# Program-order pinning of the ScalarE copies that cut weights and layer-0 rotary halves into high and low parts

A Trainium2 kernel in Tile, reviewed for correctness before it was run.

## The reference

~~~python
import math
import jax, jax.numpy as jnp
from jax import lax
import numpy as np
D_MODEL = 1024
BATCH = 1
SEQ = 1024
DEPTH = 2
N_MIXERS = 4
ROPE_THETA = 500000.0
Q_BLOCK = 128
LN_EPS = 1e-5
RMS_EPS = 1e-6
MAX_POS_OFFSET = 4096
DIFF_HEADS = 8
DIFF_HEAD_DIM = 64
FOX_HEADS = 16
FOX_HEAD_DIM = 64
MLA_HEADS = 16
MLA_NOPE = 64
MLA_ROPE = 32
MLA_V = 64
MLA_Q_RANK = 384
MLA_KV_RANK = 256
MOBA_HEADS = 16
MOBA_HEAD_DIM = 64
MOBA_BLOCK = 256
MOBA_TOPK = 3
MOBA_Q_CHUNK = 32
PARTIAL_ROT = 64 // 4
D_FF = 2816
CONV_WIDTH = 3
DEEPNORM_ALPHA = (2 * DEPTH) ** 0.25
DEEPNORM_BETA = (8 * DEPTH) ** -0.25
kernel_name = 'hybrid_interleaved_diff_fox_mla_moba_convffn'
def _n_uses(m):
    return len(range(m, DEPTH, N_MIXERS))
def diff_lambda_init(layer):
    return 0.8 - 0.6 * math.exp(-0.3 * layer)
def layer_norm(x, g, b):
    xf = x.astype(jnp.float32)
    mu = xf.mean(-1, keepdims=True)
    var = jnp.square(xf - mu).mean(-1, keepdims=True)
    y = (xf - mu) * lax.rsqrt(var + LN_EPS) * g.astype(jnp.float32) + b.astype(jnp.float32)
    return y.astype(x.dtype)
def rms_norm(x, g):
    xf = x.astype(jnp.float32)
    y = xf * lax.rsqrt(jnp.mean(xf * xf, -1, keepdims=True) + RMS_EPS) * g.astype(jnp.float32)
    return y.astype(x.dtype)
def rotary_angles(positions, rot_dim):
    inv_freq = ROPE_THETA ** (-jnp.arange(0, rot_dim, 2, dtype=jnp.float32) / rot_dim)
    ang = positions.astype(jnp.float32)[..., None] * inv_freq
    return jnp.cos(ang), jnp.sin(ang)
def apply_rotary(x, cos, sin, rot_dim):
    expand = (1,) * (x.ndim - 3)
    cos = cos.reshape(cos.shape[:2] + expand + cos.shape[-1:])
    sin = sin.reshape(sin.shape[:2] + expand + sin.shape[-1:])
    half = rot_dim // 2
    xr = x[..., :rot_dim].astype(jnp.float32)
    x1, x2 = xr[..., :half], xr[..., half:]
    rot = jnp.concatenate([x1 * cos - x2 * sin, x2 * cos + x1 * sin], -1).astype(x.dtype)
    return jnp.concatenate([rot, x[..., rot_dim:]], -1)
def causal_mask(q_start, q_len, k_len):
    q_idx = q_start + jnp.arange(q_len)
    k_idx = jnp.arange(k_len)
    return k_idx[None, :] <= q_idx[:, None]
def masked_softmax(scores, mask):
    s = jnp.where(mask, scores.astype(jnp.float32), -jnp.inf)
    return jax.nn.softmax(s, axis=-1)
def sweep_query_blocks(block_fn, seq, block):
    starts = jnp.arange(seq // block) * block
    out = lax.map(block_fn, starts)
    n, b, blk, f = out.shape
    return out.transpose(1, 0, 2, 3).reshape(b, n * blk, f)
def diff_attention(x, cos, sin, w_qkv, lam_q1, lam_k1, lam_q2, lam_k2, subln_g, w_o, lambda_init):
    B, S, _ = x.shape
    H, d = DIFF_HEADS, DIFF_HEAD_DIM
    q, k, v = jnp.split(x @ w_qkv, 3, axis=-1)
    q = apply_rotary(q.reshape(B, S, H, 2, d), cos, sin, PARTIAL_ROT).transpose(0, 2, 3, 1, 4)
    k = apply_rotary(k.reshape(B, S, H, 2, d), cos, sin, PARTIAL_ROT).transpose(0, 2, 3, 1, 4)
    v = v.reshape(B, S, H, 2 * d).transpose(0, 2, 1, 3)
    f32 = jnp.float32
    lam = (jnp.exp(jnp.sum(lam_q1.astype(f32) * lam_k1.astype(f32)))
           - jnp.exp(jnp.sum(lam_q2.astype(f32) * lam_k2.astype(f32))) + lambda_init)
    scale = d ** -0.5
    def block(start):
        qb = lax.dynamic_slice_in_dim(q, start, Q_BLOCK, axis=3)
        s = jnp.einsum('bhcqd,bhckd->bhcqk', qb, k) * scale
        p = masked_softmax(s, causal_mask(start, Q_BLOCK, S))
        a = (p[:, :, 0] - lam * p[:, :, 1]).astype(v.dtype)
        o = jnp.einsum('bhqk,bhkd->bqhd', a, v)
        o = rms_norm(o, subln_g) * (1.0 - lambda_init)
        return o.reshape(B, Q_BLOCK, H * 2 * d)
    return sweep_query_blocks(block, S, Q_BLOCK) @ w_o
def forgetting_attention(x, w_in, b_f, w_o):
    B, S, _ = x.shape
    H, d = FOX_HEADS, FOX_HEAD_DIM
    q, k, v, f_logit = jnp.split(x @ w_in, [H * d, 2 * H * d, 3 * H * d], axis=-1)
    q = q.reshape(B, S, H, d).transpose(0, 2, 1, 3)
    k = k.reshape(B, S, H, d).transpose(0, 2, 1, 3)
    v = v.reshape(B, S, H, d).transpose(0, 2, 1, 3)
    log_f = jax.nn.log_sigmoid((f_logit + b_f).astype(jnp.float32))
    c = jnp.cumsum(log_f, axis=1).transpose(0, 2, 1)
    scale = d ** -0.5
    def block(start):
        qb = lax.dynamic_slice_in_dim(q, start, Q_BLOCK, axis=2)
        cb = lax.dynamic_slice_in_dim(c, start, Q_BLOCK, axis=2)
        s = (jnp.einsum('bhqd,bhkd->bhqk', qb, k).astype(jnp.float32) * scale
             + cb[..., :, None] - c[..., None, :])
        p = masked_softmax(s, causal_mask(start, Q_BLOCK, S)).astype(v.dtype)
        o = jnp.einsum('bhqk,bhkd->bqhd', p, v)
        return o.reshape(B, Q_BLOCK, H * d)
    return sweep_query_blocks(block, S, Q_BLOCK) @ w_o
def latent_attention(x, cos, sin, w_down, q_norm_g, kv_norm_g, w_uq, w_ukv, w_o):
    B, S, _ = x.shape
    H = MLA_HEADS
    c_q, c_kv, k_rope = jnp.split(x @ w_down, [MLA_Q_RANK, MLA_Q_RANK + MLA_KV_RANK], axis=-1)
    c_q = rms_norm(c_q, q_norm_g)
    c_kv = rms_norm(c_kv, kv_norm_g)
    q = (c_q @ w_uq).reshape(B, S, H, MLA_NOPE + MLA_ROPE)
    q_nope = q[..., :MLA_NOPE].transpose(0, 2, 1, 3)
    q_rope = apply_rotary(q[..., MLA_NOPE:], cos, sin, MLA_ROPE).transpose(0, 2, 1, 3)
    kv = (c_kv @ w_ukv).reshape(B, S, H, MLA_NOPE + MLA_V)
    k_nope = kv[..., :MLA_NOPE].transpose(0, 2, 1, 3)
    v = kv[..., MLA_NOPE:].transpose(0, 2, 1, 3)
    k_rope = apply_rotary(k_rope, cos, sin, MLA_ROPE)
    scale = (MLA_NOPE + MLA_ROPE) ** -0.5
    def block(start):
        qn = lax.dynamic_slice_in_dim(q_nope, start, Q_BLOCK, axis=2)
        qr = lax.dynamic_slice_in_dim(q_rope, start, Q_BLOCK, axis=2)
        s = (jnp.einsum('bhqd,bhkd->bhqk', qn, k_nope)
             + jnp.einsum('bhqr,bkr->bhqk', qr, k_rope)) * scale
        p = masked_softmax(s, causal_mask(start, Q_BLOCK, S)).astype(v.dtype)
        o = jnp.einsum('bhqk,bhkd->bqhd', p, v)
        return o.reshape(B, Q_BLOCK, H * MLA_V)
    return sweep_query_blocks(block, S, Q_BLOCK) @ w_o
def moba_attention(x, cos, sin, w_qkv, w_o):
    B, S, _ = x.shape
    H, d, BS, QC = MOBA_HEADS, MOBA_HEAD_DIM, MOBA_BLOCK, MOBA_Q_CHUNK
    q, k, v = jnp.split(x @ w_qkv, 3, axis=-1)
    q = apply_rotary(q.reshape(B, S, H, d), cos, sin, PARTIAL_ROT).transpose(0, 2, 1, 3)
    k = apply_rotary(k.reshape(B, S, H, d), cos, sin, PARTIAL_ROT).transpose(0, 2, 1, 3)
    v = v.reshape(B, S, H, d).transpose(0, 2, 1, 3)
    nb = -(-S // BS)
    pad = nb * BS - S
    k_blocks = jnp.pad(k, ((0, 0), (0, 0), (0, pad), (0, 0))).reshape(B, H, nb, BS, d)
    v_blocks = jnp.pad(v, ((0, 0), (0, 0), (0, pad), (0, 0))).reshape(B, H, nb, BS, d)
    k_mean = k_blocks.astype(jnp.float32).mean(axis=3).astype(k.dtype)
    topk = min(MOBA_TOPK, max(nb - 1, 1))
    bidx = jnp.arange(B)[:, None, None, None]
    hidx = jnp.arange(H)[None, :, None, None]
    scale = d ** -0.5
    def chunk(start):
        qc = lax.dynamic_slice_in_dim(q, start, QC, axis=2)
        cur = start // BS
        gate = jnp.einsum('bhqd,bhnd->bhqn', qc, k_mean).astype(jnp.float32)
        gate = jnp.where(jnp.arange(nb) < cur, gate, -jnp.inf)
        _, idx = lax.top_k(gate, topk)
        sel_ok = idx < cur
        k_sel = k_blocks[bidx, hidx, idx]
        v_sel = v_blocks[bidx, hidx, idx]
        s_sel = jnp.einsum('bhqd,bhqnkd->bhqnk', qc, k_sel).reshape(B, H, QC, topk * BS)
        k_own = lax.dynamic_index_in_dim(k_blocks, cur, axis=2, keepdims=False)
        v_own = lax.dynamic_index_in_dim(v_blocks, cur, axis=2, keepdims=False)
        s_own = jnp.einsum('bhqd,bhkd->bhqk', qc, k_own)
        own_mask = (cur * BS + jnp.arange(BS))[None, :] <= (start + jnp.arange(QC))[:, None]
        s = jnp.concatenate([s_sel, s_own], -1) * scale
        mask = jnp.concatenate([jnp.repeat(sel_ok, BS, axis=-1),
                                jnp.broadcast_to(own_mask, (B, H, QC, BS))], -1)
        p = masked_softmax(s, mask).astype(v.dtype)
        p_sel = p[..., :topk * BS].reshape(B, H, QC, topk, BS)
        o = (jnp.einsum('bhqnk,bhqnkd->bqhd', p_sel, v_sel)
             + jnp.einsum('bhqk,bhkd->bqhd', p[..., topk * BS:], v_own))
        return o.reshape(B, QC, H * d)
    return sweep_query_blocks(chunk, S, QC) @ w_o
def conv_ffn(x, w_in, conv_w, conv_b, w_out):
    gate, up = jnp.split(x @ w_in, 2, axis=-1)
    gate = lax.conv_general_dilated(
        gate, conv_w[:, None, :], window_strides=(1,), padding=[(CONV_WIDTH - 1, 0)],
        dimension_numbers=('NWC', 'WIO', 'NWC'), feature_group_count=D_FF) + conv_b
    return (jax.nn.silu(gate) * up) @ w_out
def setup_inputs(seed: int = 0) -> dict:
    key = jax.random.key(seed)
    keys = iter(jax.random.split(key, 32))
    f32 = jnp.float32
    def normal(shape, std):
        return std * jax.random.normal(next(keys), shape, f32)
    def gain(shape):
        return 1.0 + normal(shape, 0.02)
    n_diff, n_fox, n_mla, n_moba = [_n_uses(m) for m in range(N_MIXERS)]
    D = D_MODEL
    beta = DEEPNORM_BETA
    x = normal((BATCH, SEQ, D), 1.0)
    offset = jax.random.randint(next(keys), (BATCH, 1), 0, MAX_POS_OFFSET, dtype=jnp.int32)
    positions = jnp.arange(SEQ, dtype=jnp.int32)[None, :] + offset
    diff_w = DIFF_HEADS * 2 * DIFF_HEAD_DIM
    fox_w = FOX_HEADS * FOX_HEAD_DIM
    moba_w = MOBA_HEADS * MOBA_HEAD_DIM
    return {
        'x': x,
        'positions': positions,
        'diff_w_qkv': normal((n_diff, D, 3 * diff_w), D ** -0.5),
        'diff_lambda_q1': normal((n_diff, DIFF_HEAD_DIM), 0.1),
        'diff_lambda_k1': normal((n_diff, DIFF_HEAD_DIM), 0.1),
        'diff_lambda_q2': normal((n_diff, DIFF_HEAD_DIM), 0.1),
        'diff_lambda_k2': normal((n_diff, DIFF_HEAD_DIM), 0.1),
        'diff_subln_g': gain((n_diff, 2 * DIFF_HEAD_DIM)),
        'diff_w_o': normal((n_diff, diff_w, D), beta * diff_w ** -0.5),
        'fox_w_in': normal((n_fox, D, 3 * fox_w + FOX_HEADS), D ** -0.5),
        'fox_b_f': jax.random.uniform(next(keys), (n_fox, FOX_HEADS), f32, 1.0, 5.0),
        'fox_w_o': normal((n_fox, fox_w, D), beta * fox_w ** -0.5),
        'mla_w_down': normal((n_mla, D, MLA_Q_RANK + MLA_KV_RANK + MLA_ROPE), D ** -0.5),
        'mla_q_norm_g': gain((n_mla, MLA_Q_RANK)),
        'mla_kv_norm_g': gain((n_mla, MLA_KV_RANK)),
        'mla_w_uq': normal((n_mla, MLA_Q_RANK, MLA_HEADS * (MLA_NOPE + MLA_ROPE)), MLA_Q_RANK ** -0.5),
        'mla_w_ukv': normal((n_mla, MLA_KV_RANK, MLA_HEADS * (MLA_NOPE + MLA_V)), MLA_KV_RANK ** -0.5),
        'mla_w_o': normal((n_mla, MLA_HEADS * MLA_V, D), beta * (MLA_HEADS * MLA_V) ** -0.5),
        'moba_w_qkv': normal((n_moba, D, 3 * moba_w), D ** -0.5),
        'moba_w_o': normal((n_moba, moba_w, D), beta * moba_w ** -0.5),
        'ffn_w_in': normal((DEPTH, D, 2 * D_FF), D ** -0.5),
        'ffn_conv_w': normal((DEPTH, CONV_WIDTH, D_FF), CONV_WIDTH ** -0.5),
        'ffn_conv_b': normal((DEPTH, D_FF), 0.02),
        'ffn_w_out': normal((DEPTH, D_FF, D), beta * D_FF ** -0.5),
        'ln1_g': gain((DEPTH, D)),
        'ln1_b': normal((DEPTH, D), 0.02),
        'ln2_g': gain((DEPTH, D)),
        'ln2_b': normal((DEPTH, D), 0.02),
    }
def reference(x, positions, diff_w_qkv, diff_lambda_q1, diff_lambda_k1, diff_lambda_q2, diff_lambda_k2,
              diff_subln_g, diff_w_o, fox_w_in, fox_b_f, fox_w_o, mla_w_down, mla_q_norm_g, mla_kv_norm_g,
              mla_w_uq, mla_w_ukv, mla_w_o, moba_w_qkv, moba_w_o, ffn_w_in, ffn_conv_w, ffn_conv_b,
              ffn_w_out, ln1_g, ln1_b, ln2_g, ln2_b):
    cos_p, sin_p = rotary_angles(positions, PARTIAL_ROT)
    cos_m, sin_m = rotary_angles(positions, MLA_ROPE)
    h = x
    for i in range(DEPTH):
        m, u = i % N_MIXERS, i // N_MIXERS
        if m == 0:
            y = diff_attention(h, cos_p, sin_p, diff_w_qkv[u], diff_lambda_q1[u], diff_lambda_k1[u],
                               diff_lambda_q2[u], diff_lambda_k2[u], diff_subln_g[u], diff_w_o[u],
                               diff_lambda_init(i))
        elif m == 1:
            y = forgetting_attention(h, fox_w_in[u], fox_b_f[u], fox_w_o[u])
        elif m == 2:
            y = latent_attention(h, cos_m, sin_m, mla_w_down[u], mla_q_norm_g[u], mla_kv_norm_g[u],
                                 mla_w_uq[u], mla_w_ukv[u], mla_w_o[u])
        else:
            y = moba_attention(h, cos_p, sin_p, moba_w_qkv[u], moba_w_o[u])
        h = layer_norm(DEEPNORM_ALPHA * h + y, ln1_g[i], ln1_b[i])
        f = conv_ffn(h, ffn_w_in[i], ffn_conv_w[i], ffn_conv_b[i], ffn_w_out[i])
        h = layer_norm(DEEPNORM_ALPHA * h + f, ln2_g[i], ln2_b[i])
    return h
_drawn_inputs = setup_inputs
def setup_inputs(seed=0):
    import zlib
    import numpy as np
    out = dict(_drawn_inputs(seed))
    spreads = {}
    factors = {'diff_lambda_q1': 7.16,
     'diff_lambda_k1': 5.199,
     'diff_lambda_q2': 64.0,
     'diff_subln_g': 22.235,
     'ffn_conv_b': 8.0}
    for name, (base, spread) in spreads.items():
        noise = np.random.default_rng([zlib.crc32(name.encode()), seed]).standard_normal(out[name].shape)
        drawn = base * np.exp(spread * noise) if base else spread * noise
        out[name] = __import__('jax').numpy.asarray(drawn.astype(out[name].dtype))
    for name, factor in factors.items():
        out[name] = (out[name] * factor).astype(out[name].dtype)
    return out
~~~

## The kernel before

This version passed the check below.

Parts that the change does not touch are left out, as marked.

~~~python
import math
from contextlib import ExitStack
from functools import partial
import numpy as np
import concourse.bass as bass
from concourse import mybir
F32 = mybir.dt.float32
F32R = mybir.dt.float32r
BF16 = mybir.dt.bfloat16
I32 = mybir.dt.int32
AF = mybir.ActivationFunctionType
ALU = mybir.AluOpType
AX = mybir.AxisListType
PSUM = bass.MemoryType.PSUM
DRAM = bass.MemoryType.DRAM
P = 128
S = 1024
D = 1024
KT = D // P
NP = 8
FF = 2816
NF = FF // P
DH = 64
ALPHA = math.sqrt(2.0)
LN_EPS = 1e-5
RMS_EPS = 1e-6
LAM_INIT = 0.2
BIG = 3.0e38
ROPE_THETA = 500000.0
AHEAD = 6
EARLY = 8
D_EV, D_ROT, D_CUT, D_TV = 1, (9, 10), ((16, 16), (22, 24)), 1
W_CUT = 3
D_V = 5, 9
LAG, VLAG, W_C = 1, 0, 2
FL = 1
TR = ((0, 1), (2, 3, 4), (5, 6, 7), ())
PIN = 1
PSF, PSN, PN17 = (0,), 3, 0
PN1, PN2, PN3 = 256, 0, 256
PF = (0, 0, 0, 0)
S2, S3 = 1, 1
M7, G4 = 15, 5
T_ST, N_R, N_A = 2, 4, 6
X0_A, X0_B, X1 = 1, 2.5, 14
W_V, FRAC = 1, 0
POOL_SUMS = (1, 2, 5, 6, 7)
class Trunk:
    def __init__(self, ctx, tc, ins, out):
        self.tc, self.nc = tc, tc.nc
        self.i, self.out = ins, out
        pool = lambda **k: ctx.enter_context(tc.tile_pool(**k))
        self.cp = pool(name="const", bufs=1)
        self.xp = pool(name="act", bufs=16)
        self.wp = pool(name="wgt", bufs=3)
        self.qp = pool(name="qkv", bufs=7)
        self.tp = pool(name="tmp", bufs=4)
        self.pp = pool(name="prob", bufs=5)
        self.tt = pool(name="probT", bufs=3)
        self.lp = pool(name="bcast", bufs=2)
        self.sp = pool(name="small", bufs=8)
        self.ps = pool(name="psS", bufs=2, space=PSUM)
        self.pm = pool(name="psM", bufs=4, space=PSUM)
        self.dr = pool(name="scr", bufs=1, space=DRAM)
        self.nid = 0
    def nm(self, s):
        self.nid += 1
        return f"{s}_{self.nid}"
    def small(self, w=1, tag="sm", bufs=8):
        return self.sp.tile([P, w], F32, tag=f"{tag}{w}", name=self.nm(tag), bufs=bufs)
    def tmp(self, dt=F32, pool=None, tag="t", **k):
        return (pool or self.tp).tile([P, 1024], dt, tag=tag, name=self.nm(tag), **k)
    def split(self, hi, lo, src, scale=None):
        nc = self.nc
        nc.scalar.activation(hi, src, AF.Copy, scale=1.0 if scale is None else scale)
        if scale is None:
            nc.vector.tensor_tensor(lo, src, hi.bitcast(F32), op=ALU.subtract)
        else:
            nc.vector.scalar_tensor_tensor(
                lo, src, scale, hi.bitcast(F32), op0=ALU.mult, op1=ALU.subtract)
    def mm3(self, out, wh, wl, xh, xl, start, stop, onto=False):
        mm = partial(self.nc.tensor.matmul, skip_group_check=onto)
        mm(out, wh, xh, start=start, stop=False)
        mm(out, wh, xl, start=False, stop=False)
        mm(out, wl, xh, start=False, stop=stop)
    def weight(self, src):
        return self.cut(self.fetch(src))
    def fetch(self, src):
        st = self.wp.tile([P, 1024], F32, tag="wst", name=self.nm("wst"), bufs=2)
        self.nc.sync.dma_start(st, src)
        return st
    def cut(self, st, alt=None):
        if alt:
            wh, wl = alt
        else:
            wh = self.wp.tile([P, 1024], F32R, tag="wh", name=self.nm("wh"))
            wl = self.wp.tile([P, 1024], F32R, tag="wl", name=self.nm("wl"))
        self.split(wh, wl, st)
        return wh, wl
    def consts(self):
        nc, cp, i = self.nc, self.cp, self.i
        self.ident = cp.tile([P, P], F32, name="ident")
        nc.sync.dma_start(self.ident, i["ident"])
        mask = self.spare()[:, :P]
        nc.sync.dma_start(mask, i["mask"])
        self.mask = cp.tile([P, S], BF16, name="mask")
        nc.gpsimd.memset(self.mask[:, :S - P], 0.0)
        nc.vector.tensor_scalar(self.mask[:, S - P:], mask, -1.0, None, op0=ALU.mult)
        self.qz = [[cp.tile([P, P], F32R, name=f"qz{h}{b}") for b in range(2)] for h in range(2)]
        for h in range(2):
            for t in self.qz[h]:
                nc.gpsimd.memset(t[64 - 64 * h:128 - 64 * h, :].bitcast(F32), 0.0)
        self.nz = [0, 0]
        self.ones = cp.tile([P, P], F32R, name="ones")
        nc.vector.memset(self.ones.bitcast(F32), 1.0)
        self.cw, self.cb = [], []
        for l in range(2):
            cw = cp.tile([P, NF, 3], F32, name=f"cw{l}")
            cb = cp.tile([P, NF], F32, name=f"cb{l}")
            nc.sync.dma_start(cw, i["cw"][l])
            nc.sync.dma_start(cb, i["cb"][l])
            self.cw.append(cw)
            self.cb.append(cb)
        self.eps_rms = cp.tile([P, 1], F32, name="eps_rms")
        nc.vector.memset(self.eps_rms, RMS_EPS)
        self.eps_ln = cp.tile([P, 1], F32, name="eps_ln")
        nc.vector.memset(self.eps_ln, LN_EPS)
        self.gsub = cp.tile([P, 1], F32, name="gsub")
        nc.sync.dma_start(self.gsub, i["subln"])
        nc.vector.tensor_scalar(self.gsub, self.gsub, (1.0 - LAM_INIT) * -0.5 / P, None, op0=ALU.mult)
    def lam(self):
        nc = self.nc
        lv = self.spare()[:, :4 * DH].rearrange("p (a d) -> p a d", a=4)
        nc.sync.dma_start(lv, self.i["lam"].broadcast_to([P, 4, DH]))
        d = self.cp.tile([P, 2], F32, name="lamd")
        for j in range(2):
            nc.vector.tensor_tensor(lv[:, 2 * j], lv[:, 2 * j], lv[:, 2 * j + 1], op=ALU.mult)
            nc.vector.tensor_reduce(d[:, j:j + 1], lv[:, 2 * j], axis=AX.X, op=ALU.add)
        nc.scalar.activation(d, d, AF.Exp)
        self.nlam = self.cp.tile([P, 1], F32, name="nlam")
        nc.vector.tensor_tensor(self.nlam, d[:, 1:2], d[:, 0:1], op=ALU.subtract)
        nc.vector.tensor_scalar(self.nlam, self.nlam, -LAM_INIT, None, op0=ALU.add)
    def spare(self, dt=F32):
        return self.qp.tile([P, 1024], dt, tag="q1", name=self.nm("sp"))
    def rope_angles(self):
        nc, q = self.nc, self.nc.gpsimd
        rot = self.rot = self.cp.tile([P, 2], F32, name="rot")
# ... lines 148 to 168 left out
    def rope_tables(self):
# ... lines 170 to 174 left out
        tab = self.lp.tile([P, 1024], F32, tag="lg", name="rope")
        self.cos, self.sin = tab[:, 0:512], tab[:, 512:1024]
        for t, dst, name in ((cos, self.cos, "rc"), (sin, self.sin, "rs")):
            dr = self.dr.tile([64, 512], F32, name=name)
            for h2 in range(2):
                for h in range(2):
                    rows = 32 * h2 + 16 * h
                    q.dma_start(dr[rows:rows + 16].rearrange("f (k j) -> (f k) j", j=P),
                                t[64 * h2:64 * h2 + 64])
            for j in range(2):
                q.dma_start(dst[64 * j:64 * j + 64], dr)
    def exp_table(self):
        nc = self.nc
        with self.tc.tile_critical(no_gpsimd_drain=True):
            nc.scalar.preload_act_table_set("natural_log_exp_and_others")
            for t in self.angles[2:]:
                nc.scalar.copy(t[:, :1], t[:, :1])
    def xtile(self, which):
        return self.xp.tile([P, 512], F32R, tag=which, name=self.nm(which))
    def load_x(self, c, kts=range(0, KT, 2)):
        for kt in kts:
            st = self.tmp(pool=self.pp, tag="p")
            self.nc.sync.dma_start(
                st.rearrange("p (k n) -> p k n", k=2),
                self.i["xT"][:, kt:kt + 2, c * 512:c * 512 + 512])
            for j in range(2):
                h, l = self.xtile("xh"), self.xtile("xl")
                self.split(h, l, st[:, j * 512:j * 512 + 512])
                self.xh[kt + j, c], self.xl[kt + j, c] = h, l
    def dense_steps(self, ps, wh, wl, c, m=P):
        for kt in range(KT):
            self.mm3(ps, wh[:, kt * m:kt * m + m], wl[:, kt * m:kt * m + m],
                     self.xh[kt, c], self.xl[kt, c], kt == 0, kt == KT - 1)
            yield
    def dense(self, *a):
        for _ in self.dense_steps(*a):
            pass
    def mbank(self):
        return self.pm.tile([P, 512], F32, tag="m", name=self.nm("m"))
    def sbank(self):
        return self.ps.tile([P, 1024], F32, tag="s", name=self.nm("s"))
    def qtile(self, par):
        return self.qp.tile([P, 1024], F32R, tag=f"q{par}", name=self.nm("q"))
    def move(self, *pairs):
        for dst, src in pairs:
            self.nc.sync.dma_start(dst.bitcast(F32), src.bitcast(F32))
    def split_q(self, l, par, src, scale, sl, lo):
        a, b = par[0][:, sl], par[1][:, sl]
        self.split(a, lo, src, scale)
        hi = slice(0, 64) if l else slice(64, P)
        lo_ = slice(64, P) if l else slice(0, 64)
        self.move((b[hi], a[64:]), (b[lo_], lo[64:]), (a[64:], lo[:64]))
    def split_k(self, l, p, t, src, sl):
        a, b, lo = t[2][:, sl], t[3][:, sl], t[4][:, sl]
        self.split(a, lo, src)
        self.move((b[64:], a[64:]), (b[:64], a[64:]), (a[64:], a[:64]))
        if l:
            self.move((t[7][:64, sl], lo[64:]))
            if p:
                self.sum_rows(p, t, sl)
    def sum_rows(self, p, t, sl):
        for h in range(2):
            self.nc.sync.dma_start(t[4 + 3 * h][64:66, sl].bitcast(F32), self.cd[:, 2 * p + h, sl])
    def after(self, n, fn, *args):
        self.queue.append([n, partial(fn, *args)])
    def step(self):
        next(self.fill, None)
        self.pulse()
    def pulse(self):
        for e in self.queue:
            e[0] -= 1
        due = [e for e in self.queue if e[0] <= 0]
        self.queue = [e for e in self.queue if e[0] > 0]
        for e in due:
            e[1]()
    def ahead(self, i):
        if i < len(self.slabs):
            self.stage[i] = self.fetch(self.slabs[i])
    def ready(self, i):
        if i < len(self.slabs):
            self.w[i] = self.cut(self.stage.pop(i))
    def first_loads(self):
        nc = self.nc
        st = [self.wp.tile([P, 1024], F32, tag="wst", name=self.nm("wst"), bufs=2) for _ in range(2)]
        for s in range(2):
            self.w[s] = [self.wp.tile([P, 1024], F32R, tag=t, name=self.nm(t)) for t in ("wh", "wl")]
        for n in range(2):
            for s in range(2):
                ns = slice(n * 512, n * 512 + 512)
                nc.sync.dma_start(st[s][:, ns], self.slabs[s][:, ns])
                self.split(*[t[:, ns] for t in self.w[s]], st[s][:, ns])
                self.load_x(0, (4 * n + 2 * s,))
        self.rope_tables()
        self.load_x(1)
        self.w[2] = self.weight(self.slabs[2])
    def first_pair_rotary(self, t):
        dst = [self.tmp() for s in range(3)]
        self.xh, self.xl = {}, {}
        with self.tc.tile_critical(no_gpsimd_drain=True):
            self.nc.scalar.preload_act_table_set("trig_and_small")
        self.rope_angles()
# ... lines 276 to 292 left out
        for c in range(2):
# ... lines 294 to 297 left out
            if c == 0:
                self.turn(dst, r, 1)
                self.halves(dst, t, 1, 0)
                self.halves(dst, t, 1, 1)
            self.after(2 + 2 * c, self.turn_v, 0, c, dst[2], *t[5:7], True)
        self.ahead(4)
    def first_pair(self, l, t):
# ... lines 305 to 307 left out
        for c in range(2):
            if c == 1:
                self.transposes(self.acc, 1, range(2))
                self.turn_v(l, 0, dst, *t[5:7])
                self.transposes(self.acc, 1, range(2, KT), True)
                self.gate_logits(1)
                self.forget_gates()
# ... lines 315 to 320 left out
            if c:
                self.forget_sums(t)
                self.after(3, self.turn_v, l, c, dst, *t[5:7], True)
    def project(self, l, p, t):
        dst, r, i = [None] * 3, {}, 3 * p
        order = ((0, 0), (1, 0), (0, 1), (1, 1), (2, 0), (2, 1)) if l == 0 else \
            [(s, c) for s in range(3) for c in range(2)]
        for n, (s, c) in enumerate(order):
            if l == 0:
                if n in (1, 4):
                    self.ahead(i + 2 + n // 4)
                elif n in (0, 2, 5):
                    self.after(W_CUT, self.ready, i + (1, 0, 2, 0, 0, 3)[n])
                if n == 5 and p < NP - 1:
                    self.ahead(i + 4)
            else:
                (self.ready if c else self.ahead)(i + s + 1)
            if s == 2 and p == NP - 1:
                self.out_ahead(l, c)
            ps = self.mbank()
            yield from self.dense_steps(ps, *self.w[i + s], c)
            if c == 0 and (l == 0 or s == 2):
                dst[s] = self.tmp()
            self.after(D_EV, self.result, l, p, s, c, ps, dst[s], t)
            if l == 0 and s == 1:
                self.after(D_EV + 1, self.gather, dst, r, c)
                self.after(D_ROT[c], self.turn, dst, r, c)
                for j in range(2):
                    self.after(D_CUT[c][j], self.halves, dst, t, c, j)
            if s == 2:
                self.after(D_V[c], self.turn_v, l, c, dst[2], *t[5:7], True)
            if c:
                del self.w[i + s]
    def result(self, l, p, s, c, ps, dst, t):
        sl = slice(c * 512, c * 512 + 512)
        if dst is not None:
            self.nc.scalar.activation(dst[:, sl], ps, AF.Copy, scale=-DH ** -0.5 if s == 0 else 1.0)
        elif s == 0:
            if c == 0:
                self.qlo = self.tp.tile([P, 1024], F32R, tag="t", name=self.nm("ql"))
            self.split_q(l, t[:2], ps, -DH ** -0.5, sl, self.qlo[:, sl])
        else:
            self.split_k(l, p, t, ps, sl)
    def halves(self, dst, t, c, j):
        sl = slice(c * 512, c * 512 + 512)
        if j == 0:
            self.split_q(0, t[:2], dst[0][:, sl], None, sl, dst[0][:, sl].bitcast(F32R))
        else:
            self.split_k(0, 0, t, dst[1][:, sl], sl)
    def gather(self, dst, r, c):
        if "t" not in r:
            r["t"] = self.tmp()
        t = r["t"][:, c * 512:c * 512 + 512]
        for j, x in enumerate(dst[:2]):
            for h in range(2):
                rows = 64 * j + 32 * h
                n = slice(c * 512 + h * 256, c * 512 + h * 256 + 256)
                self.nc.sync.dma_start(t[rows:rows + 32, :256], x[48:80, n])
                for y in range(2):
                    self.nc.sync.dma_start(t[rows + y:rows + 32:2, 256:], x[49 - y:80:2, n])
    def turn(self, dst, r, c):
        nc = self.nc
        t = r["t"][:, c * 512:c * 512 + 512]
        r1, r2, cs = t[:, :256], t[:, 256:], slice(c * 256, c * 256 + 256)
        nc.vector.tensor_tensor(r2, r2, self.sin[:, cs], op=ALU.mult)
        nc.vector.tensor_tensor(r1, r1, self.cos[:, cs], op=ALU.mult)
        nc.vector.tensor_tensor(r2, r2, r1, op=ALU.add)
        for j, x in enumerate(dst[:2]):
            for h in range(2):
                rows = 64 * j + 32 * h
                nc.sync.dma_start(x[48:80, c * 512 + h * 256:c * 512 + h * 256 + 256], r2[rows:rows + 32])
    def turn_v(self, l, g, vf, va, vb, wait=False):
        tb = self.mbank()
        for j in range(4):
            self.nc.tensor.transpose(tb[:, j * P:j * P + P],
                                     vf[:, (4 * g + j) * P:(4 * g + j + 1) * P], self.ident)
        if wait:
            self.after(D_TV, self.cut_v, l, g, tb, va, vb)
        else:
            self.cut_v(l, g, tb, va, vb)
    def cut_v(self, l, g, tb, va, vb):
        if l == 0:
            self.split(va[:, g * 512:g * 512 + 512], vb[:, g * 512:g * 512 + 512], tb)
        else:
            t3 = tb.rearrange("p (k d) -> p k d", k=4)
            v3 = [t.rearrange("p (k d) -> p k d", k=8)[:, 4 * g:4 * g + 4] for t in (va, vb)]
            for h in range(2):
                self.split(v3[h][:, :, 64 * h:64 * h + 64],
                           v3[h][:, :, 64 - 64 * h:128 - 64 * h], t3[:, :, 64 * h:64 * h + 64])
    def scores(self, l, q, kd, kl, h, qt):
        nc = self.nc
        r, rows = (0, slice(0, 66)) if l else (64 * h, slice(0, P))
# ... lines 413 to 417 left out
        for c in range((ln + 511) // 512):
            ks = slice(c * 512, min(c * 512 + 512, ln))
            nc.tensor.matmul(sb[:, ks], q[:, qt * P:qt * P + P], kd[:, ks], start=True, stop=False)
            nc.tensor.matmul(sb[:, ks], qz[rows], kl[rows, ks], start=False, stop=True)
        mn = self.small(tag="nm")
        nc.vector.tensor_tensor_reduce(sb[:, :ln], sb[:, :ln], self.mask[:, S - ln:], 1.0, BIG,
# ... lines 424 to 434 left out
    def diff_scores(self, t, qt, j, pr, pts):
# ... lines 436 to 439 left out
        pt = self.tmp(pool=self.wp, tag="wst", bufs=2) if j else self.tmp(pool=self.pp, tag="p")
        nc.scalar.activation(pt[:, :ln], sb[:, :ln], AF.Exp, bias=mn, scale=-1.0, accum_out=lsum)
        yield
        rs = self.small(tag="rs")
# ... lines 444 to 457 left out
    def diff_values(self, of, ob, c4):
# ... lines 459 to 461 left out
        sr = self.tp.tile([P, 512], F32R, tag="sq", name=self.nm("sq"), bufs=1)
        hi, lo = sr[:, :256], sr[:, 256:]
        ms, done = ob[:, 256:], []
        nc.scalar.activation(ms, osl, AF.Square)
        nc.scalar.copy(hi, ms)
        nc.vector.tensor_tensor(lo, ms, hi.bitcast(F32), op=ALU.subtract)
        for _ in range(FL):
            yield
        yield
        def sums():
            nc.tensor.matmul(ms, self.ones, hi, start=True, stop=False)
            nc.tensor.matmul(ms, self.ones, lo, start=False, stop=True)
            done.append(True)
        self.after(1, sums)
        yield
        while not done:
            yield
        sq, rd = self.tp.tile([P, 256], F32, tag="sr", name=self.nm("sr"), bufs=1), ob[:, :256]
        nc.scalar.activation(rd, ms, AF.Ln, scale=1.0 / P, bias=self.eps_rms)
        nc.scalar.activation(rd, rd, AF.Exp, scale=-0.5)
        nc.scalar.activation(sq, rd, AF.Square)
        yield
# ... lines 484 to 486 left out
    def otile(self):
        return self.tp.tile([P, 1024], F32, tag="of", name=self.nm("of"), bufs=1)
    def gate_logits(self, c):
        nc = self.nc
        if c == 0:
# ... lines 492 to 495 left out
            for t in self.qz[0] + self.qz[1]:
                nc.gpsimd.memset(t[64:66, :].bitcast(F32), 1.0)
            self.split(*self.wf, st)
            self.bf = self.cp.tile([16, 1], F32, name="bf")
            nc.sync.dma_start(self.bf, self.i["bf"])
            self.z = self.tmp()
            self.zd = self.dr.tile([16, 1024], F32, name="zd")
# ... lines 503 to 508 left out
    def forget_gates(self):
# ... lines 510 to 517 left out
        nc.vector.scalar_tensor_tensor(u, z, -1.0, z, op0=ALU.mult, op1=ALU.max)
        nc.scalar.activation(e, u, AF.Exp, scale=-1.0)
        nc.vector.tensor_scalar(u, e, 2.0, None, op0=ALU.add)
        nc.vector.reciprocal(u, u)
# ... lines 522 to 530 left out
    def forget_sums(self, t):
        nc, c = self.nc, self.c
        tb = self.mbank()
        nc.tensor.matmul(tb[:, 0:1], self.tri, c[:, P - 1:P], start=True, stop=True)
        nc.vector.tensor_scalar(c, c, tb[:, 0:1], None, op0=ALU.add)
        hl = self.chl[:, :P], self.chl[:, P:]
        self.split(*hl, c)
        self.cd = self.dr.tile([2, 16, 1024], F32, name="cd")
        for j in range(2):
# ... lines 540 to 543 left out
        self.cq = self.cp.tile([P, 16, 8], F32, name="cq")
# ... lines 545 to 553 left out
    def fox_scores(self, p, h, t, qt, pts):
# ... lines 555 to 560 left out
        pt = self.tmp() if qt % 4 == 3 else self.tmp(pool=self.pp, tag="p")
        nc.scalar.activation(pt[:, :ln], sb[:, :ln], AF.Exp, bias=mn, scale=-1.0, accum_out=lsum)
        yield
        rs = self.small(tag="rs")
# ... lines 565 to 574 left out
    def attention(self, l):
        nc = self.nc
        self.od = self.dr.tile([NP, P, 1024], F32, name=f"od{l}")
        tiles = lambda p: [self.qtile((p + l) % 2) for _ in range(7)] + \
            ([self.lp.tile([P, 1024], F32R, tag="lg", name=self.nm("kb"))] if l else [])
# ... lines 580 to 588 left out
        for p in range(NP):
            nxt = tiles(p + 1) if p < NP - 1 else None
            if nxt is not None:
                self.fill, n = self.project(l, p + 1, nxt), 48
            else:
# ... lines 594 to 632 left out
    def tick(self, live, values, job):
        ready = []
        if job is not None:
            g = job[1]()
            next(g)
# ... lines 638 to 643 left out
        for e in live:
# ... lines 645 to 649 left out
            if e[1] == 2 + LAG + VLAG:
                if e[2] is not None:
                    ready.append(e[2])
            else:
# ... lines 654 to 665 left out
    def accumulate(self, acc, ps, alpha):
        if alpha is None:
            self.nc.vector.tensor_tensor(acc, ps, acc, op=ALU.add)
        else:
            self.nc.vector.scalar_tensor_tensor(acc, acc, alpha, ps, op0=ALU.mult, op1=ALU.add)
    def fetch_o(self, l, k):
        t = self.lp.tile([P, 1024], F32, tag="lg", name=self.nm("og")) if l == 0 and k < 2 else self.tmp()
        self.nc.sync.dma_start(t, self.od[k])
        self.og[k] = t
    def load_o(self, k, src=None, cs=(0, 1)):
        src = self.og[k] if src is None else src
        for c in cs:
            self.oh[k, c], self.ol[k, c] = self.xtile("xh"), self.xtile("xl")
            self.split(self.oh[k, c], self.ol[k, c], src[:, c * 512:c * 512 + 512])
    def o_lhs(self, k, tt):
        ts = slice(tt % 4 * P, tt % 4 * P + P)
        return self.oh[k, tt // 4][:, ts], self.ol[k, tt // 4][:, ts]
    def load_acc(self, tt):
        a = self.qp.tile([P, 1024], F32, tag=f"q{self.own}", name=self.nm("acc")) if tt < 7 else \
# ... lines 685 to 687 left out
    def accumulate(self, tt, n, ps, alpha, norm=None):
        a = self.acc[tt][:, n * 512:n * 512 + 512]
        self.nc.vector.scalar_tensor_tensor(
            a, a, alpha, ps, op0=ALU.mult, op1=ALU.add,
            **({} if norm is None else {"accum_out": norm.sums[:, tt, n:n + 1]}))
    def out_mm(self, ps, k, tt, n, first, last):
        wh, wl = self.w[24 + k]
        ns = slice(n * 512, n * 512 + 512)
        self.mm3(ps, *self.o_lhs(k, tt), wh[:, ns], wl[:, ns], k == first, k == last)
    def out_ahead(self, l, c):
        if c == 0:
# ... lines 699 to 737 left out
    def out_late(self, l):
# ... lines 739 to 751 left out
        for k in range(4, 7):
# ... lines 753 to 755 left out
            if k == 4:
                self.w[31] = self.cut(self.stage.pop(31), [
                    self.tt.tile([P, 1024], F32R, tag="pt", name=self.nm("wa")) for _ in range(2)])
# ... lines 759 to 775 left out
        self.w.clear()
    def transposes(self, acc, c, kts=range(KT), pair=False):
        for kt in kts:
            tb = self.sbank()[:, :512] if pair and kt % 2 else self.mbank()
# ... lines 780 to 782 left out
            h, l = self.xtile("xh"), self.xtile("xl")
            self.split(h, l, tb)
            self.xh[kt, c], self.xl[kt, c] = h, l
    def turned(self, kt, c):
# ... lines 787 to 799 left out
    def x_second(self):
# ... lines 801 to 818 left out
        for i in range(4):
# ... lines 820 to 823 left out
            self.after(X1 + 22 + 2 * i, t4, i)
    def x_split(self, m, i, src):
        if m in (1, 3, 5, 7):
            h, l = self.xtile("xh"), self.xtile("xl")
        else:
            par = self.own if m == 6 or (m == 4 and i < 3) else 1 - self.own
            hl = self.qtile(par)
            h, l = hl[:, :512], hl[:, 512:]
        self.split(h, l, src)
        self.x[m, i] = h, l
    def up_operand(self, g, u, m):
        lo, hi = slice(0, 512), slice(512, 1024)
        tt = self.nc.vector.tensor_tensor
        if m == 5:
            tt(u[:, lo], u[:, lo], u[:, hi], op=ALU.add)
        elif m == 6:
            tt(g[:, lo], u[:, lo], g[:, lo], op=ALU.subtract)
        elif m == 3:
            tt(u[:, lo], g[:, hi], g[:, lo], op=ALU.subtract)
        elif m == 7:
            tt(g[:, lo], u[:, hi], g[:, lo], op=ALU.subtract)
        src = {1: g, 2: g, 3: u, 4: u, 5: u, 6: g, 7: g}[m][:, hi if m in (2, 4) else lo]
        self.flip = not self.flip
        hl = self.wp.tile([P, 1024], F32R, tag="wh" if self.flip else "wl", name=self.nm("wo"))
        self.split(hl[:, :512], hl[:, 512:], src)
        return hl
    def up_steps(self, l, acc):
        nc = self.nc
        self.flip = False
        st, early = {}, []
        seq = [(0, 1), (1, 1), (0, 2), (1, 2), (2, 1), (2, 2)]
# ... lines 855 to 858 left out
        def make(f, m):
            d = st.setdefault(f, {})
            if m == 1:
                d["wg"] = self.tmp(pool=self.tt, tag="pt") if f == 2 else \
                    self.wp.tile([P, 1024], F32, tag="wst", name=self.nm("wg"), bufs=2)
# ... lines 864 to 886 left out
        def take(f, m):
            d = st[f]
            ps = d[m]
            lo, hi = slice(0, 512), slice(512, 1024)
            if m == 1:
                d["g"] = self.qp.tile([P, 1024], F32, tag=f"q{1 - self.own}", name=self.nm("sg")) \
                    if f < 2 else self.tmp(pool=self.pp, tag="p")
            elif m == 5:
                d["b"] = self.tmp(pool=self.tt, tag="pt")
            dst = d["b" if m in (5, 7, 4) else "g"][:, lo if m in (1, 2, 5, 7) else hi]
            if m in (1, 5, 6, 4):
                nc.scalar.copy(dst, ps)
# ... lines 899 to 915 left out
    def gated(self, l, f, d):
# ... lines 917 to 919 left out
        t = self.tmp()
        nc.scalar.activation(t, g, AF.Identity, scale=cw[:, f, 2:3], bias=cb[:, f:f + 1])
        nc.vector.scalar_tensor_tensor(t[:, 1:], g[:, :1023], cw[:, f, 1:2], t[:, 1:],
                                       op0=ALU.mult, op1=ALU.add)
# ... lines 924 to 926 left out
        if f == NF - 1:
            with self.tc.tile_critical(no_gpsimd_drain=True):
                nc.scalar.preload_act_table_set("natural_log_exp_and_others")
                nc.scalar.copy(t[:, :1], t[:, :1])
# ... lines 931 to 933 left out
    def down_steps(self, l):
        nc = self.nc
        H = NF // 2
# ... lines 937 to 948 left out
        def load_a(k, *blocks):
            nonlocal n_h
            for r in blocks:
                if r == 12 or (r, k) == (22, H - 1):
                    if n_h % 2 == 0:
                        self.half = self.qp.tile([P, 1024], F32, tag=f"q{1 - self.own}", name=self.nm("ha"))
                    a[r, k] = self.half[:, n_h % 2 * 512:n_h % 2 * 512 + 512]
                    n_h += 1
                else:
                    tag = "xh" if (3 * k + (11, 21, 22).index(r)) % 2 == 0 else "xl"
                    a[r, k] = self.xp.tile([P, 512], F32, tag=tag, name=self.nm("ha"))
                c = r // 10 - 1
                nc.sync.dma_start(a[r, k], self.ad[(r % 10 - 1) * H + k][:, c * 512:c * 512 + 512])
        lo, hi = slice(0, 512), slice(512, 1024)
        def load_b(n, k):
            def tile(narrow):
                return self.wp.tile([P, 1024], F32, tag="wst", name=self.nm("wb"), bufs=2) if narrow else \
                    self.tmp(pool=self.tt, tag="pt")
            def half(tag):
                return self.xp.tile([P, 512], F32, tag=tag, name=self.nm("hb"))
            w = self.i["wd"][l]
            if n == 3:
                b["t", k], b[21, k] = half("xh"), half("xl")
                nc.sync.dma_start(b["t", k], self.t2[k])
                nc.sync.dma_start(b[21, k], w[H + k][:, lo])
                return
            t = tile(k % 2)
            if n == 0:
                nc.sync.dma_start(t, w[k])
                b[11, k], b[12, k] = t[:, lo], t[:, hi]
            elif n == 1:
                nc.sync.dma_start(t[:, lo], self.t1[k])
                nc.sync.dma_start(t[:, hi], w[H + k][:, hi])
                b["t", k], b[22, k] = t[:, lo], t[:, hi]
            else:
                nc.sync.dma_start(t, w[H + k])
                b[21, k], b[22, k] = t[:, lo], t[:, hi]
                b[12, k] = half("xl" if k % 2 else "xh")
                nc.sync.dma_start(b[12, k], w[k][:, hi])
        def sides(m, k):
            def sub(dst, x, y, op=ALU.subtract):
# ... lines 990 to 1001 left out
            if m == 3:
                x = self.tp.tile([P, 512], F32, tag="t", name=self.nm("ds"))
# ... lines 1004 to 1011 left out
        def make(m, k):
            nonlocal n_a
            self.flip = not self.flip
            bt = self.wp.tile([P, 1024], F32R, tag="wh" if self.flip else "wl", name=self.nm("wo"))
            j = n_a % 6
            n_a += 1
            at = self.qtile(1 - self.own) if j == 0 else \
                self.tp.tile([P, 1024], F32R, tag="of", name=self.nm("oa"), bufs=1) if j == 1 else \
                self.pp.tile([P, 1024], F32R, tag="p", name=self.nm("oa"))
            ops[m, k] = at, bt
            for t, src in zip((at, bt), sides(m, k)):
                self.split(t[:, lo], t[:, hi], src)
        banks = {}
        def product(m, ks):
# ... lines 1026 to 1034 left out
            for j in range(4):
                js = slice(j * P, j * P + P)
                jl = slice(512 + j * P, 512 + j * P + P)
                for k in ks:
                    x, w = ops[m, k]
                    self.mm3(banks[m][j], x[:, js], x[:, jl], w[:, lo], w[:, hi],
                             k == 0 and not more, k == H - 1, more)
                if ks[-1] == H - 1 and (j or m == 4):
# ... lines 1043 to 1065 left out
        LEAD, G = 10, 2
# ... lines 1067 to 1080 left out
        def load_acc(tt):
            t = self.qp.tile([P, 1024], F32, tag=f"q{self.own}", name=self.nm("acc")) if tt < 7 else \
# ... lines 1083 to 1098 left out
    def run(self):
        dram = lambda n, k: self.dr.tile([k, P, 1024], F32, name=n)
        self.hd, self.hs = dram("hd", 8), dram("hs", 8)
        self.ad = [self.dr.tile([P, 1024], F32, name=f"ad{f}") for f in range(NF)]
        self.t1, self.t2 = [[self.dr.tile([P, 512], F32, name=f"{n}_{k}") for k in range(NF // 2)]
# ... lines 1104 to 1110 left out
class Values:
    def __init__(self, k, l, p, c4, pts, t, last, h=0):
        self.k, self.l, self.p, self.c4, self.pts, self.last, self.h = k, l, p, c4, pts, last, h
        self.v = t[5 + h:6 + h] if l else t[5:7]
        self.kp, self.tb, self.hl, self.ob, self.end, self.over = 0, [], [], None, None, False
    def turn(self, n):
        m = 0
# ... lines 1118 to 1133 left out
    def evacuate(self):
        k = self.k
        for tb, w, parts in self.tb:
            hl = k.tt.tile([P, 1024], F32R, tag="pt", name=k.nm("pt"))
            k.split(hl[:, :w], hl[:, 512:512 + w], tb[:, :w])
            self.hl.append((hl, parts))
        self.tb = []
    def products(self):
        k, mm = self.k, self.k.nc.tensor.matmul
        if self.hl and self.ob is None:
            self.ob = k.mbank()
        for hl, parts in self.hl:
            for kt, col, q0, n in parts:
# ... lines 1147 to 1151 left out
                else:
                    mm(o, self.v[0][:, vs], h, start=first, stop=False)
                    mm(o, self.v[0][:, vs], l, start=False, stop=last)
                if last:
                    of = k.of_tile(self.p)
# ... lines 1157 to 1159 left out
    def finish(self):
        if self.end is not None and next(self.end, True):
            self.over = True
            if self.last and self.p < NP - 1:
                self.k.nc.sync.dma_start(self.k.od[self.p], self.k.ofs.pop(self.p))
class Ffn:
# ... lines 1166 to 1175 left out
    def run(self):
        self.k.x_second()
        last = None
        for i, (_, run, after) in enumerate(self.steps):
# ... lines 1180 to 1182 left out
            run()
            if last is not None:
                last()
            last = after
        if last is not None:
            last()
class Norm:
    def __init__(self, k, acc, which, l):
        self.k, self.acc, self.which, self.l = k, acc, which, l
        nc = k.nc
        self.sums = k.sp.tile([P, 8, 2], F32, tag="sums", name=k.nm("sums"), bufs=2)
        self.g, self.b = [k.lp.tile([P, 1024], F32, tag="lg", name=k.nm("lg")) for _ in range(2)]
        nc.sync.dma_start(self.g, k.i[f"{which}_g"][l:l + 1].broadcast_to([P, 1024]))
        nc.sync.dma_start(self.b, k.i[f"{which}_b"][l:l + 1].broadcast_to([P, 1024]))
        nc.scalar.activation(self.g, self.g, AF.Copy, scale=-0.5)
        self.final = which == "ln2" and l == 1
    def norm(self, tt):
# ... lines 1200 to 1206 left out
    def stats(self, tt, st=None):
        k, nc = self.k, self.k.nc
        st = self.tiles(tt) if st is None else st
        j = tt - st[0]
        nm, v = st[1][j], st[2][:, j:j + 1]
        nc.vector.tensor_scalar(nm, self.sums[:, tt, 0:1], self.sums[:, tt, 1:2], -1.0 / D,
                                op0=ALU.add, op1=ALU.mult)
        junk = k.tp.tile([P, 1024], BF16, tag="sq", name=k.nm("junk"), bufs=1)
        nc.scalar.activation(junk, self.acc[tt], AF.Square, bias=nm, accum_out=v)
        return st
    def root(self, st):
        nc, (_, _, v, y, t) = self.k.nc, st
        nc.scalar.activation(y, v, AF.Ln, scale=1.0 / D, bias=self.k.eps_ln)
        nc.scalar.activation(y, y, AF.Exp, scale=-0.5)
        nc.vector.tensor_scalar(v, v, 1.0 / D, LN_EPS, op0=ALU.mult, op1=ALU.add)
        if v.shape[1] == 1:
# ... lines 1223 to 1227 left out
    def apply(self, st, tt):
# ... lines 1229 to 1235 left out
        if n:
            nc.vector.tensor_tensor(t, nm, y, op=ALU.mult)
            nc.scalar.activation(a[:, h0], a[:, h0], AF.Identity, scale=y, bias=t)
            nc.gpsimd.tensor_tensor(a[:, h0], a[:, h0], self.g[:, h0], op=ALU.mult)
        u = k.tmp(pool=k.tt, tag="pt") if self.final and tt > 3 else a
# ... lines 1241 to 1296 left out
def kernel(**inputs):
# ... lines 1298 to 1300 left out
    arrays = _layout(inputs)
    nc = bacc.Bacc("TRN2", target_bir_lowering=False, num_devices=1, dynamic_dma_scratch_size=1024)
    aps = {k: nc.dram_tensor(f"in_{k}", v.shape, mybir.dt.from_np(v.dtype), kind="ExternalInput").ap()
           for k, v in arrays.items()}
    out = nc.dram_tensor("out", (S, D), F32, kind="ExternalOutput").ap()
# ... lines 1306 to 1311 left out
~~~

## The change

The kernel represents fp32 operands as an F32R high part and a residual, made by a ScalarE copy followed by a VectorE subtract. The change lets `split` mark its ScalarE copy with `tc.keep_in_program_order`, and turns this on for weight slabs in `cut` and for the layer-0 query and key pieces in `halves`. The aim is to stop the scheduler from hoisting this preparatory work ahead of the softmax exponentials on ScalarE. The hand-tuned delays in `project` (`W_CUT`, `D_CUT`) then decide where the copies land. The arithmetic is unchanged.

~~~diff
--- before.py
+++ after.py
@@ -69,11 +69,13 @@
     def small(self, w=1, tag="sm", bufs=8):
         return self.sp.tile([P, w], F32, tag=f"{tag}{w}", name=self.nm(tag), bufs=bufs)
     def tmp(self, dt=F32, pool=None, tag="t", **k):
         return (pool or self.tp).tile([P, 1024], dt, tag=tag, name=self.nm(tag), **k)
-    def split(self, hi, lo, src, scale=None):
-        nc = self.nc
-        nc.scalar.activation(hi, src, AF.Copy, scale=1.0 if scale is None else scale)
+    def split(self, hi, lo, src, scale=None, pin=False):
+        nc = self.nc
+        i = nc.scalar.activation(hi, src, AF.Copy, scale=1.0 if scale is None else scale)
+        if pin:
+            self.tc.keep_in_program_order(i)
         if scale is None:
             nc.vector.tensor_tensor(lo, src, hi.bitcast(F32), op=ALU.subtract)
         else:
             nc.vector.scalar_tensor_tensor(
@@ -94,9 +96,9 @@
             wh, wl = alt
         else:
             wh = self.wp.tile([P, 1024], F32R, tag="wh", name=self.nm("wh"))
             wl = self.wp.tile([P, 1024], F32R, tag="wl", name=self.nm("wl"))
-        self.split(wh, wl, st)
+        self.split(wh, wl, st, pin=True)
         return wh, wl
     def consts(self):
         nc, cp, i = self.nc, self.cp, self.i
         self.ident = cp.tile([P, P], F32, name="ident")
@@ -217,17 +219,17 @@
         return self.qp.tile([P, 1024], F32R, tag=f"q{par}", name=self.nm("q"))
     def move(self, *pairs):
         for dst, src in pairs:
             self.nc.sync.dma_start(dst.bitcast(F32), src.bitcast(F32))
-    def split_q(self, l, par, src, scale, sl, lo):
+    def split_q(self, l, par, src, scale, sl, lo, pin=False):
         a, b = par[0][:, sl], par[1][:, sl]
-        self.split(a, lo, src, scale)
+        self.split(a, lo, src, scale, pin)
         hi = slice(0, 64) if l else slice(64, P)
         lo_ = slice(64, P) if l else slice(0, 64)
         self.move((b[hi], a[64:]), (b[lo_], lo[64:]), (a[64:], lo[:64]))
-    def split_k(self, l, p, t, src, sl):
+    def split_k(self, l, p, t, src, sl, pin=False):
         a, b, lo = t[2][:, sl], t[3][:, sl], t[4][:, sl]
-        self.split(a, lo, src)
+        self.split(a, lo, src, pin=pin)
         self.move((b[64:], a[64:]), (b[:64], a[64:]), (a[64:], a[:64]))
         if l:
             self.move((t[7][:64, sl], lo[64:]))
             if p:
@@ -363,11 +365,11 @@
             self.split_k(l, p, t, ps, sl)
     def halves(self, dst, t, c, j):
         sl = slice(c * 512, c * 512 + 512)
         if j == 0:
-            self.split_q(0, t[:2], dst[0][:, sl], None, sl, dst[0][:, sl].bitcast(F32R))
+            self.split_q(0, t[:2], dst[0][:, sl], None, sl, dst[0][:, sl].bitcast(F32R), True)
         else:
-            self.split_k(0, 0, t, dst[1][:, sl], sl)
+            self.split_k(0, 0, t, dst[1][:, sl], sl, True)
     def gather(self, dst, r, c):
         if "t" not in r:
             r["t"] = self.tmp()
         t = r["t"][:, c * 512:c * 512 + 512]
~~~

## The check

The check is the build for the chip, then a run in the instruction-level simulator with its race detector on. The run must end, and the outputs must be finite and agree with the reference within bounds. The ways it can end:

A. it passes
B. a data race: two accesses to the same memory (SBUF, PSUM or DRAM) that nothing orders, a PSUM bank conflict among them
C. a semaphore race: a wait that different increments can meet, or an increment or clear that is not ordered with a wait and can change what the wait sees
D. deadlock or hang: instructions wait on each other for ever, whether the build finds the cycle, the simulator stops, or the run times out
E. NaN or inf turns up in an output or on the way
F. wrong values: finite, but they differ from the reference by more than the check allows
G. a read of memory that was never written or still holds another tile's data, or an access out of bounds
H. the build refuses the kernel: no space, an operand or instruction that the hardware rules do not allow, or a check of the builder such as low-precision accumulation
I. the chip stops the program with an error

## The review, before the run

**What changes.** No operand, shape, dtype or tile is altered. The only new effect is an ordering constraint on some ScalarE copies. Tile still derives every semaphore, so races, stale reads and wrong values are unlikely. The serious risk is a cycle: a pinned copy kept behind an earlier ScalarE instruction that waits for a slot only that copy can release.

**Tag `wst`, two slots: the least trusted place.** Staged weights use it through `fetch`. Layer-0 probabilities use it too: `pt = self.tmp(pool=self.wp, tag="wst", bufs=2) if j else ...`.
- In `project`, step 8n+1 begins product n. `ahead(i + 2 + n // 4)` stages slab i+3 at step 33 (n=4).
- At step 41 (n=5) the code queues `self.after(W_CUT, self.ready, i + 3)` and at once calls `self.ahead(i + 4)`.
- With `W_CUT = 3`, and the pulse of step 41 counting as the first, the cut of slab i+3 is emitted at step 43.
- From step 41 to step 43 both `wst` slots therefore belong to slabs i+3 and i+4.
- A j=1 exponential emitted in that window must follow slab i+4 in the tag's first-write order, so it needs slab i+3 released. Unpinned, the cut can be hoisted. Pinned behind the exponential, it closes a cycle that the build would report.
- There are 48 fill steps against 16 (qt, j) score units, about three steps per unit. A j=1 exponential thus comes about once in six steps, and the window spans two step gaps.
- That is roughly a one-in-three chance, repeated for projected pairs 1 to 6 with much the same schedule. The lines of `attention` and `tick` that place the steps are not shown, so this is not closed.
- Elsewhere in these pairs only one slab is staged: i+2 over steps 9–19, i+3 over steps 33–41, and i+4 until step 3 of the next pair. The other slot stays free for `pt`.

**Tags `wh`/`wl`, three slots.** The layer-0 cut of i+1 takes the slot of i-2, i+2 takes i-1, and i+3 takes i, whose last product is n=2. All those matmuls precede the cut in program order. Layer 1 cuts i+s+1 at c=1, when slab i+s-2 is finished. Safe.

**Layer 1 and `wst`.** `fox_scores` puts `pt` in tags `t` and `p`, never `wst`, so that cycle cannot form there.

**`halves` and tag `t`, four slots.** The c=0 pieces come at steps 32 and later. The c=1 pieces fall at about steps 54 and 56, that is 6 and 8 of the next pair. The next `dst[0]` is first written at about step 9, after them. `r["t"]` is free by then as well. No earlier ScalarE write waits on a pinned half.

**`q0`/`q1`, seven slots.** `halves` first writes the next pair's tiles well after the previous same-parity pair's scores were emitted. Safe.

**First loads.** Slabs 0 and 1 use `split` without a pin. `self.weight(self.slabs[2])` is pinned after both, so the two staging tiles it follows are already released in program order. Safe.

**Output weights.** `out_ahead` and `out_late` also reach `cut`, one call with `alt` tiles of tag `pt`. Their bodies are mostly hidden, so some cycle risk remains there.

**Arguments.** `self.split(a, lo, src, scale, pin)` matches the new signature. `split_k` passes `pin=pin`. The trailing `True` in both `halves` calls lands on `pin`. `i` is the returned instruction. The one interface risk is `keep_in_program_order` itself, which no visible earlier line uses.

**Numerics and PSUM.** The same copies and subtracts run on the same data. Banks and accumulation groups are untouched. The activation table sets stay inside `tile_critical`.

**Balance.** One concrete cycle is possible, but only if a j=1 exponential falls in a two-step window and the pin also binds against unpinned ScalarE work. Everything else visible follows a consistent program order.

A 0.51, B 0.01, C 0.01, D 0.40, E 0.01, F 0.01, G 0.01, H 0.03, I 0.01

Forecast: A.

## The result

The version deadlocked.

~~~text
DeadlockException: Deadlock detected!
Tile wst_186_1035 (needed by I-1036, InstActivation from kernel.py::443) is waiting for a slot of tag 'wst' of pool 'wgt' (bufs=2); all of that tag's slots are held by wst_170_952, wst_179_1013.
Tile s_191_1073 (needed by I-1074, InstMatmult from kernel.py::422) is waiting for a slot of tag 's' of pool 'psS' (bufs=2); all of that tag's slots are held by s_172_984, s_181_1021.
If the tiles on a line above must be live at the same time, raise bufs= for their tag or give some of them another tag.
  line 1308, in kernel: with tile.TileContext(nc) as tc:
~~~

## The repair

A later version passed the same check. Against the failing version:

~~~diff
--- before.py
+++ after.py
@@ -85,25 +85,25 @@
         mm(out, wh, xh, start=start, stop=False)
         mm(out, wh, xl, start=False, stop=False)
         mm(out, wl, xh, start=False, stop=stop)
     def weight(self, src):
         return self.cut(self.fetch(src))
     def fetch(self, src):
         st = self.wp.tile([P, 1024], F32, tag="wst", name=self.nm("wst"), bufs=2)
         self.nc.sync.dma_start(st, src)
         return st
-    def cut(self, st, alt=None):
+    def cut(self, st, alt=None, pin=False):
         if alt:
             wh, wl = alt
         else:
             wh = self.wp.tile([P, 1024], F32R, tag="wh", name=self.nm("wh"))
             wl = self.wp.tile([P, 1024], F32R, tag="wl", name=self.nm("wl"))
-        self.split(wh, wl, st, pin=True)
+        self.split(wh, wl, st, pin=pin)
         return wh, wl
     def consts(self):
         nc, cp, i = self.nc, self.cp, self.i
         self.ident = cp.tile([P, P], F32, name="ident")
         nc.sync.dma_start(self.ident, i["ident"])
         mask = self.spare()[:, :P]
         nc.sync.dma_start(mask, i["mask"])
         self.mask = cp.tile([P, S], BF16, name="mask")
         nc.gpsimd.memset(self.mask[:, :S - P], 0.0)
@@ -246,21 +246,21 @@
         for e in self.queue:
             e[0] -= 1
         due = [e for e in self.queue if e[0] <= 0]
         self.queue = [e for e in self.queue if e[0] > 0]
         for e in due:
             e[1]()
     def ahead(self, i):
         if i < len(self.slabs):
             self.stage[i] = self.fetch(self.slabs[i])
-    def ready(self, i):
+    def ready(self, i, pin=False):
         if i < len(self.slabs):
-            self.w[i] = self.cut(self.stage.pop(i))
+            self.w[i] = self.cut(self.stage.pop(i), pin=pin)
     def first_loads(self):
         nc = self.nc
         st = [self.wp.tile([P, 1024], F32, tag="wst", name=self.nm("wst"), bufs=2) for _ in range(2)]
         for s in range(2):
             self.w[s] = [self.wp.tile([P, 1024], F32R, tag=t, name=self.nm(t)) for t in ("wh", "wl")]
         for n in range(2):
             for s in range(2):
                 ns = slice(n * 512, n * 512 + 512)
                 nc.sync.dma_start(st[s][:, ns], self.slabs[s][:, ns])
@@ -325,22 +325,24 @@
                 self.after(3, self.turn_v, l, c, dst, *t[5:7], True)
     def project(self, l, p, t):
         dst, r, i = [None] * 3, {}, 3 * p
         order = ((0, 0), (1, 0), (0, 1), (1, 1), (2, 0), (2, 1)) if l == 0 else \
             [(s, c) for s in range(3) for c in range(2)]
         for n, (s, c) in enumerate(order):
             if l == 0:
                 if n in (1, 4):
                     self.ahead(i + 2 + n // 4)
+                elif n == 5 and p == NP - 1:
+                    self.ready(i + 3)
                 elif n in (0, 2, 5):
-                    self.after(W_CUT, self.ready, i + (1, 0, 2, 0, 0, 3)[n])
-                if n == 5 and p < NP - 1:
-                    self.ahead(i + 4)
+                    self.after(W_CUT, self.ready, i + (1, 0, 2, 0, 0, 3)[n], True)
+                    if n == 5:
+                        self.after(W_CUT + 1, self.ahead, i + 4)
             else:
                 (self.ready if c else self.ahead)(i + s + 1)
             if s == 2 and p == NP - 1:
                 self.out_ahead(l, c)
             ps = self.mbank()
             yield from self.dense_steps(ps, *self.w[i + s], c)
             if c == 0 and (l == 0 or s == 2):
                 dst[s] = self.tmp()
             self.after(D_EV, self.result, l, p, s, c, ps, dst[s], t)
~~~

## Which parts matter

Each of these was run through the same check:

- only the part of the repair at lines 94 to 94 (from `def cut(self, st, alt=None):`) of the failing version: deadlocked, as before
- the repair without its part at lines 100 to 100 (from `self.split(wh, wl, st, pin=True)`) of the failing version: passed the check
- the repair without its part at lines 334 to 337 (from `elif n in (0, 2, 5):`) of the failing version: passed the check

## Why

**The waiter.** The change adds two lines in `split`, so `kernel.py::443` is the exponential in `diff_scores`. A `wst` tile there means the j=1 branch: `pt = self.tmp(pool=self.wp, tag="wst", bufs=2) if j else ...`. The second message line, `kernel.py::422`, is the first matmul of `scores`.

**Code order.** `project` stages slab i+3 at n=4 (step 33). At n=5 (step 41) it queues the cut of slab i+3 with `self.after(W_CUT, self.ready, ...)` and at once runs `self.ahead(i + 4)`. With `W_CUT = 3`, and one pulse per step, the cut is emitted at step 43. A j=1 exponential emitted between the second fetch and the cut finds both `wst` slots taken by slabs.

**Who waits for whom.** In code order: fetch of i+3, fetch of i+4, exponential, cut of i+3. The exponential waits for a slot, and the first to come free is slab i+3's, after its cut. With `self.split(wh, wl, st, pin=True)` the cut's ScalarE copy must stay behind the exponential, so neither moves. Slab i+4 is cut later still, in the next `project`. Before the change the copy could be scheduled ahead of the exponential, because its staged data depends on nothing the exponential does.

**The second line is a consequence.** `s_172_984` and `s_181_1021` are score banks, which the exponentials read and so release. The stuck exponential and those after it keep them, so the matmul wanting `s_191_1073` starves.

**The holders.** The message does not say whether `wst_170_952` and `wst_179_1013` are slabs or probabilities, since `fetch` and `tmp` give the same name prefix. Their second numbers, which run with the instruction numbers (`wst_186_1035` is needed by `I-1036`), lie 61 apart. Two fetches 24 steps apart (n=1 and n=4) would have at least 72 projection matmuls between them, so that pair is excluded. The n=4 and n=5 fetches, 24 matmuls apart, fit. The last projected pair is excluded too: six pairs of attention come before it, each with 16 units creating at least three names, so name 170 would already be passed. The runs below support the same reading.

**The repair.** It has two cures, and each was enough without the other.
- The `project` part emits the cut first and fetches later: `self.after(W_CUT + 1, self.ahead, i + 4)` puts the fetch at step 44, after the cut at step 43. Only one slab is then staged, and the other slot serves `pt`. Without line 100 of the repair, so with every cut still pinned, the check passed. The pin is therefore compatible with this order.
- The `pin=pin` part makes the pin optional. Without the `project` part no call passes `True`, so no cut is pinned, and the check passed. That removes the cycle by giving back the scheduler's freedom, and gives up the change's purpose for weights.

Both remove the cycle rather than silence the check. Among the weight cuts, the full repair keeps the pin only on the delayed layer-0 ones in `project`; the pins in `halves` stay too.

`def cut(self, st, alt=None, pin=False)` alone deadlocked as before, since line 100 still passed `pin=True`. It and the new `ready` signature are plumbing.

**Not involved.** The pins in `halves` stayed in both passing variants. The pins on layer-1, startup and output-weight cuts stayed in the variant without line 100.

**Not settled.** No run separates the delayed `ahead` from the immediate `self.ready(i + 3)` for the last pair. Moving only the `ahead` call is the likely minimum, not run. The exact step of the exponential depends on lines left out.

## On a chip

The fault never reaches a chip: the builder found the cycle on line 1308, `with tile.TileContext(nc) as tc:`, before there was a program. If the same order were forced by hand with semaphores, the Trainium skill's PSUM page says ScalarE's queue is strict FIFO, so the copy behind the waiting exponential could not start and the kernel would hang (not run).

## The review in hindsight

The review named the cause and chose another letter. It found the two `wst` slots, the j=1 exponential, the steps 41 to 43 with slabs i+3 and i+4 both staged, and the difference between a hoistable and a pinned cut. It put D at 0.40 and forecast A.

What went wrong is the weighing. "That is roughly a one-in-three chance, repeated for projected pairs 1 to 6 with much the same schedule" replaced a missing guarantee by a frequency. It took the exponentials as evenly spaced and the six windows as nearly one draw. Where the steps fall is in lines left out, but no visible line keeps a j=1 exponential out of the window, so the suspicion was never closed.

The balance also made the cycle depend on whether "the pin also binds against unpinned ScalarE work". The visible exponential carries no pin. By the stated aim of the change the pin exists to hold the copies behind those exponentials, so that condition was already granted.

The review's safe verdicts on `halves`, layer 1 and the first loads agree with the passing variants. Its doubt about the output weights was not borne out in the passing variant that kept their cuts pinned.

## What to carry to other kernels

When an instruction is pinned to program order, list the slots it releases and every earlier instruction on its engine that needs a slot of the same tag. If all slots of that tag can be held between the allocation and the pinned release, code that passed because the scheduler hoisted the release can now deadlock. Emit the release before the next prefetch into that tag, or leave it unpinned; in the runs above either one was enough.
